# A change to a kernel

A Trainium2 kernel in Tile. Each change is traced through the code before it is run; then its result is given, and at the end why.

## The inputs

From the reference program:

~~~python
D_MODEL = 1024
BATCH = 1
SEQ = 256
DEPTH = 2
HEAD_DIM = 64
D_MIX = D_MODEL
N_HEADS_A = 4
N_HEADS_B = 4
N_HEADS_C = D_MIX // HEAD_DIM - N_HEADS_A - N_HEADS_B
ROPE_DIM = HEAD_DIM // 4
ROPE_THETA = 500000.0
MOBA_BLOCK = 256
MOBA_TOPK = 3
DSA_TOPK = 256
IDX_HEADS = 8
IDX_DIM = 64
Q_BLOCK = 128
D_FF = 2816
N_MOD = 9
RMS_EPS = 1e-6
NEG = -1e30
SPLIT_SIZES = (N_HEADS_A * HEAD_DIM, N_HEADS_A * HEAD_DIM, N_HEADS_A * HEAD_DIM,
               N_HEADS_B * HEAD_DIM, N_HEADS_B * HEAD_DIM, N_HEADS_B * HEAD_DIM,
               IDX_HEADS * IDX_DIM, IDX_DIM, IDX_HEADS,
               N_HEADS_C * HEAD_DIM, N_HEADS_C * HEAD_DIM, N_HEADS_C * HEAD_DIM)
D_IN = sum(SPLIT_SIZES)
DEPTH_2 = 4
N_MIXERS = 3
N_A = (DEPTH_2 + 2) // 3
N_B = (DEPTH_2 + 1) // 3
N_C = DEPTH_2 // 3
EPS = 1e-6
CONV_W = 4
N_MEM = 256
M_D_INNER = 2 * D_MODEL
M_HEAD_DIM = 64
M_HEADS = M_D_INNER // M_HEAD_DIM
M_GROUPS = 8
M_STATE = 128
M_IN = M_D_INNER + M_CONV_DIM + M_HEADS
def setup_inputs(seed=0):
    out = dict(first_inputs(seed))
    for name, value in second_inputs(seed + 1).items():
        if name != "x":
            out[name + "_2"] = value
    return out
def setup_inputs(seed=0):
    import zlib
    import numpy as np
    out = dict(_drawn_inputs(seed))
    spreads = {}
    factors = {'qk_g': 8.0,
     'out_g': 3.321,
     'ln_xattn_2': 8.0,
     'ln_mem_2': 8.0,
     'ln_ffn_2': 2.743,
     'm_conv_b_2': 6.522,
     'm_d_2': 4.96,
     'm_norm_w_2': 3.453,
     'h_lower_bounds_2': 8.0,
     'h_norm_w_2': 7.475,
     'g_a_log_2': 2.693,
     'g_norm_w_2': 8.0,
     'f_conv_b_2': 8.0}
    for name, (base, spread) in spreads.items():
        noise = np.random.default_rng([zlib.crc32(name.encode()), seed]).standard_normal(out[name].shape)
        drawn = base * np.exp(spread * noise) if base else spread * noise
        out[name] = __import__('jax').numpy.asarray(drawn.astype(out[name].dtype))
    for name, factor in factors.items():
        out[name] = (out[name] * factor).astype(out[name].dtype)
    return out
~~~

## The kernel

This version passes the check below. Parts that the changes do not touch are left out, as marked.

~~~python
from contextlib import ExitStack, contextmanager
import numpy as np
import concourse.bass as bass
import concourse.tile as tile
from concourse import mybir
F32 = mybir.dt.float32
F32R = mybir.dt.float32r
BF16 = mybir.dt.bfloat16
AF = mybir.ActivationFunctionType
OP = mybir.AluOpType
AX = mybir.AxisListType
PSUM = bass.MemoryType.PSUM
P = 128
T = 256
D = 1024
KC = D // P
# ... lines 17 to 34 left out
def _consts():
    i = np.arange(P)
    r, c = i[:, None], i[None, :]
    same = (r // 64) == (c // 64)
# ... lines 39 to 48 left out
    f = np.concatenate([np.asarray(m[k], np.float32) for k in CONSTS], axis=1)
    pos = np.arange(T, dtype=np.float32)
    inv = np.float32(500000.0) ** (-np.arange(0, 16, 2, dtype=np.float32) / np.float32(16))
    ang = pos[:, None] * inv[None, :].astype(np.float32)
    cos, sin = np.cos(ang).astype(np.float32), np.sin(ang).astype(np.float32)
    rope = np.concatenate([cos, cos, -sin, sin], axis=1).reshape(2, P, 32)
    rope = np.ascontiguousarray(rope.transpose(1, 0, 2)).reshape(P, 64)
    return np.ascontiguousarray(np.concatenate([f, rope], axis=1))
def _prepare(i):
    i = {k: np.ascontiguousarray(np.asarray(v)) for k, v in i.items()}
    def cols(a):
        return a.reshape(-1, P).T
    def pad(a):
        out = np.zeros((a.shape[0], P), a.dtype)
        out[:, : a.shape[1]] = a
        return out.T
    def pad32(a):
        out = np.zeros((a.shape[0], P), a.dtype)
        out[:, 32 : 32 + a.shape[1]] = a
        return out.T
    def up(w, order=None):
        lead, n = w.shape[:-2], w.shape[-1]
        w = w.reshape(-1, KC, P, n // P, P)
        if order is not None:
            w = w[:, :, :, order]
        nb = w.shape[3]
        w = w.reshape(-1, KC, P, nb // 2, 2 * P).transpose(0, 3, 2, 1, 4)
        return np.ascontiguousarray(w).reshape(*lead, nb // 2, P, KC * 2 * P)
    def down(w):
        lead, k = w.shape[:-2], w.shape[-2]
        w = w.reshape(-1, k // 256, 2, P, D).transpose(0, 1, 3, 2, 4)
        return np.ascontiguousarray(w).reshape(*lead, k // 256, P, 2 * D)
    def wide(w):
        lead, n = w.shape[:-2], w.shape[-1]
        w = w.reshape(-1, 2, 4, P, n).transpose(0, 1, 3, 2, 4)
        return np.ascontiguousarray(w).reshape(*lead, 2, P, 4 * n)
    def flat(w):
        lead, n = w.shape[:-2], w.shape[-1]
        w = w.reshape(-1, KC, P, n).transpose(0, 2, 1, 3)
        return np.ascontiguousarray(w).reshape(*lead, P, KC * n)
    o = {}
    o["xT"] = np.ascontiguousarray(i["x"][0].T.reshape(KC, P, T).transpose(1, 0, 2)).reshape(P, KC * T)
    o["memT"] = np.ascontiguousarray(i["mem_2"][0].T.reshape(KC, P, T).transpose(1, 0, 2)).reshape(P, KC * T)
    vec = {
# ... lines 93 to 96 left out
        "m_d": cols(np.repeat(i["m_d_2"], 64, axis=1)), "m_norm_w": cols(i["m_norm_w_2"]),
# ... lines 98 to 101 left out
    o["cols"] = np.ascontiguousarray(np.concatenate([vec[k] for k, _ in COLS], axis=1))
    assert o["cols"].shape == (P, NCOL)
    o["consts"] = _consts()
    o["qkg"] = np.ascontiguousarray(np.broadcast_to(i["qk_g"].reshape(1, -1), (P, DEPTH * 4 * 64)))
    w = i["w_ada"].reshape(DEPTH, D, 36, 2, P)
    o["ada"] = np.ascontiguousarray(w.transpose(0, 2, 4, 3, 1)).reshape(DEPTH, 36, P, 2 * D)
    o["crow"] = np.ascontiguousarray(np.broadcast_to(i["c"].reshape(1, D), (P, D)))
    o["w1"], o["w3"], o["w2"] = up(i["ffn_w1"]), up(i["ffn_w3"]), down(i["ffn_w2"])
    w = i["w_in"]
    seg = lambda a, b: w[..., a:b]
    o["wix1"] = wide(np.concatenate([seg(1536, 1792), seg(2112, 2120)], axis=-1))
    o["wix2"] = wide(np.concatenate([seg(1792, 2048), seg(2048, 2112)], axis=-1))
    o["wtok"] = up(np.concatenate([seg(0, 1536), seg(3144, 3656)], axis=-1))
    o["wqkc"] = up(seg(2120, 3144), [0, 4, 1, 5, 2, 6, 3, 7])
    o["wout"] = down(i["w_out"])
    o["xq"], o["xo"] = up(i["xa_q_2"]), down(i["xa_o_2"])
    w = i["xa_kv_2"]
    o["xk"] = up(w[..., :D])
    o["xv"] = up(w[..., D:])
    pad128 = lambda w: np.concatenate([w, np.zeros((*w.shape[:-1], P - w.shape[-1]), w.dtype)], axis=-1)
    w = i["m_in_w_2"]
    order = [b for g in range(8) for b in (16 + 2 * g, 17 + 2 * g, 32 + g, 40 + g, 2 * g, 2 * g + 1)]
    o["min"] = up(w[..., : 48 * P], order)
# ... lines 125 to 133 stand in the diff
    o["gin"] = up(w[..., : 48 * P], order)
    z16 = np.zeros((*w.shape[:-1], 16), w.dtype)
    o["gab"] = flat(pad128(np.concatenate([w[..., 6144:6160], z16, w[..., 6160:6176]], axis=-1)))
    o["gout"] = down(i["g_out_w_2"])
    w = i["f_up_2"]
    o["fg"], o["fu"], o["fd"] = up(w[..., :FF]), up(w[..., FF:]), down(i["f_down_2"])
    return o
def _shape_like(prepared):
    return {k: v.shape for k, v in prepared.items()}
class Normed:
    def __init__(self, net, e, sums, cols=False, out=None):
        self.net, self.e, self.sums, self.cols, self.out, self.r, self.then = net, e, sums, cols, out, None, None
    def finish(self):
        self.r = self.net.rstd(self.sums, self.cols, self.out)
        if self.then is not None:
            self.then()
class Net:
    def __init__(self, tc, a, out):
# ... lines 152 to 159 left out
        self.ps = pool("ps", 2, space=PSUM)
        self.dp = pool("dram", 1, space=bass.MemoryType.DRAM)
        self.side = []
        self.pieces, self.share, self.first, self.r0 = 2, 0, False, None
# ... lines 164 to 169 left out
        before = self.tp
# ... lines 171 to 177 left out
    def t(self, shape, tag, dtype=F32, bufs=None, pool=None):
        pool = pool or self.tp
        k = {} if bufs is None else {"bufs": bufs}
        return pool.tile(list(shape), dtype, tag=tag, name=self.name(tag), **k)
    def bank(self, tag, bufs):
        return self.ps.tile([P, 512], F32, tag=tag, name=self.name(tag), bufs=bufs)
    def acc_bank(self):
        return self.bank("acc", 4)
    def up_bank(self):
        return self.bank("up", 2)
    def ms_bank(self):
# ... lines 189 to 192 left out
    def split(self, src, hi, lo, engine=None):
        a = self.nc.scalar.activation(hi, src, AF.Copy)
        return a, (engine or self.nc.vector).tensor_tensor(lo, src, hi.bitcast(F32), op=OP.subtract)
    def slab(self, src, n=2048):
        w = self.t([P, 2048], "w", pool=self.wp)[:, :n]
        if not self.first:
            self.nc.sync.dma_start(w, src)
        hi = self.t([P, 2048], "wh", F32R, pool=self.sp)[:, :n]
        lo = self.t([P, 2048], "wl", F32R, pool=self.sp)[:, :n]
        m = n // self.pieces
        for k in range(0, n, m):
            if self.first:
                self.nc.sync.dma_start(w[:, k : k + m], src[:, k : k + m])
            e = self.nc.gpsimd if n - k <= self.share * m else self.nc.vector
            s = self.split(w[:, k : k + m], hi[:, k : k + m], lo[:, k : k + m], e)
# ... lines 208 to 211 left out
        return hi, lo
    def up_slab(self, src):
        h, l = self.slab(src)
        return h.rearrange("p (k n) -> p k n", k=KC), l.rearrange("p (k n) -> p k n", k=KC)
    def down_slab(self, src):
        h, l = self.slab(src)
        return h.rearrange("p (k n) -> p k n", k=2), l.rearrange("p (k n) -> p k n", k=2)
    def mm(self, out, lhsT, rhs, start, stop):
        self.link(self.nc.tensor.matmul(out, lhsT=lhsT, rhs=rhs, start=start, stop=stop, skip_group_check=True))
# ... lines 221 to 225 left out
    def chained(self):
        before, self.chain = self.chain, True
        yield
        self.chain = before
    def mm3(self, out, a, b, start, stop):
        self.mm(out, a[0], b[0], start, False)
        self.mm(out, a[0], b[1], False, False)
        self.mm(out, a[1], b[0], False, stop)
    def transpose(self, out, src, n=P):
        self.link(self.nc.tensor.transpose(out, src, self.ident[:n, :n]))
    def rsqrt(self, out, src, scale):
        self.act(out, src, AF.Ln, bias=self.eps, scale=scale)
        self.act(out, out, AF.Exp, scale=-0.5)
# ... lines 239 to 241 left out
        nc.vector.tensor_scalar(v, src, scale, EPS, op0=OP.mult, op1=OP.add)
# ... lines 243 to 261 left out
    def silu(self, out, src, bias=0.0):
        self.act(out, src, AF.Silu, bias=bias)
# ... lines 264 to 286 left out
        self.one = c.tile([P, 1], F32, name="one")
# ... lines 288 to 328 left out
        self.pieces = 2
# ... lines 330 to 347 left out
        for _ in range(n):
# ... lines 349 to 403 left out
    def parts_of(self, x, gain, eh, el, sums=True):
        nc, q = self.nc, None
        for n in range(KC):
            g = gain[:, n : n + 1]
            hi = eh[:, n, :T]
# ... lines 409 to 446 left out
    def scale(self, out, ps, r):
        n = out.shape[1]
        self.nc.vector.tensor_tensor(
            out, ps.rearrange("p (b t) -> p b t", b=n), r[:, :T].unsqueeze(1).to_broadcast([P, n, T]), op=OP.mult
        )
    def project(self, src, n, tag, bufs=2, bank=None):
        w = self.up_slab(src)
        ps = (bank or self.up_bank)()
        self.up_pair([ps[:, :T], ps[:, T:]], w, n)
        y = self.t([P, 2, T], tag, bufs=bufs)
        self.scale(y, ps, n.r)
        return y
    def accs(self):
        b = [self.acc_bank() for _ in range(4)]
        return [b[n // 2][:, (n % 2) * T : (n % 2 + 1) * T] for n in range(8)]
    def down_step(self, acc, w, j, g, first, last, banks=range(4)):
        for n in [2 * b + k for b in banks for k in range(2)]:
            c = slice(n * P, (n + 1) * P)
            self.mm3(acc[n], (w[0][:, j, c], w[1][:, j, c]), g, first and n % 2 == 0, last)
    def down_pair(self, acc, w, g, first, last):
        for banks in [range(b, b + 1) for b in range(4)] if last else [range(4)]:
            for j in range(2):
                self.down_step(acc, w, j, g(j), first and j == 0, last and j == 1, banks)
    def up_block(self, out, w, j, h, first, last=True):
        c = slice(j * P, (j + 1) * P)
        for k in range(KC):
            self.mm3(out, (w[0][:, k, c], w[1][:, k, c]), (h[0][:, k], h[1][:, k]), first and k == 0, last and k == KC - 1)
    def up_pair(self, out, w, n):
        if n.r is not None:
            for j in range(2):
                self.up_block(out[j], w, j, n.e, j == 0 or out[0].shape[-1] > T)
            return
        for high in (True, False):
            for k in range(KC):
                for j in range(2):
                    c = slice(j * P, (j + 1) * P)
                    if high:
                        self.mm(out[j], w[0][:, k, c], n.e[0][:, k], k == 0 and (j == 0 or out[0].shape[-1] > T), False)
                        self.mm(out[j], w[1][:, k, c], n.e[0][:, k], False, False)
                    else:
                        self.mm(out[j], w[0][:, k, c], n.e[1][:, k], False, k == KC - 1)
                if not high and k == 3:
                    with self.chained():
                        n.finish()
    def split_act(self, g, tag="g"):
        hi = self.t([P, T], tag + "h", F32R)
        lo = self.t([P, T], tag + "l", F32R)
        self.split(g, hi, lo)
        return hi, lo
    def residual(self, acc, gate=None):
        for n in range(8):
            if gate is None:
                self.nc.vector.tensor_tensor(self.x[:, n], acc[n], self.x[:, n], op=OP.add)
            else:
                self.nc.vector.scalar_tensor_tensor(
                    self.x[:, n], acc[n], gate[:, n : n + 1], self.x[:, n], op0=OP.mult, op1=OP.add
                )
    def glu(self, part, down, side):
        ns = FF // 256
        prev = acc = None
        def step(s, g):
            w = self.down_slab(down[s])
            self.down_pair(acc, w, lambda j: [x[:, j * T : (j + 1) * T] for x in g], s == 0, s == ns - 1)
        for s in range(ns):
            g = self.t([P, 2, T], "g")
            part(s, g)
            gs = [self.t([P, 512], "g" + x, F32R) for x in "hl"]
            self.split(g.rearrange("p b t -> p (b t)"), *gs)
            if s == 0:
                acc = self.accs()
            else:
                step(s - 1, prev)
            prev = gs
            side(s)
        step(ns - 1, prev)
        return acc
    def swiglu(self, l, i):
# ... lines 524 to 526 left out
        def part(s, g):
            s1 = self.t([P, 2, T], "s1")
            if s == 0:
                ps = [self.acc_bank() for _ in range(4)]
                for k, x in enumerate((w1, w3)):
                    w = self.up_slab(x[0])
                    self.up_pair([b[:, : T + 2] for b in ps[2 * k : 2 * k + 2]], w, e)
# ... lines 534 to 536 left out
                for j in range(4):
                    self.scale(y[:, j : j + 1], ps[j][:, :T], e.r)
                    nc.vector.tensor_copy(c[:, j : j + 1], ps[j][:, T : T + 1])
                for j in range(2):
                    self.silu(s1[:, j], y[:, j], c[:, j : j + 1])
                    nc.vector.scalar_tensor_tensor(
                        g[:, j], y[:, 2 + j], c[:, 2 + j : 3 + j], s1[:, j], op0=OP.add, op1=OP.mult
                    )
                return
            ps = []
            for x in (w1, w3):
                w = self.up_slab(x[s])
                ps.append(self.up_bank())
                self.up_block(ps[-1][:, :T], w, 0, h, True)
                self.up_block(ps[-1][:, T:], w, 1, h, False)
            ps = [x.rearrange("p (b t) -> p b t", b=2) for x in ps]
            self.silu(s1, ps[0])
            nc.vector.tensor_tensor(g, ps[1], s1, op=OP.mult)
        acc = self.glu(part, a["w2"][l, i], lambda s: self.run_side(1 + s % 2))
        self.residual(acc, self.mod_gate(l, 2 * i, 0.5))
    def proj_tokens(self, name, l, n, h):
        return self.proj_tokens_from(self.a[name][l], n, h)
# ... lines 559 to 567 stand in the diff
            c = slice(t * P, (t + 1) * P)
            for k in range(4):
                kk = 4 * q + k
                self.mm3(ps[t], (h[0][:, kk, c], h[1][:, kk, c]), (wh[:, k], wl[:, k]), kk == 0, kk == KC - 1)
    def rotate(self, q, t=None):
        nc = self.nc
        if t is not None:
            q = q.unsqueeze(1)
        z, n = q.shape[1:3]
        ro = self.rope if t is None else self.rope[:, t : t + 1]
        bc = lambda a, b: ro[:, :, a:b].unsqueeze(2).to_broadcast([P, z, n, b - a])
        u = self.t([P, 8, 16], "ropeu")[:, : z * n].rearrange("p (z n) d -> p z n d", z=z)
        v = self.t([P, 8, 16], "ropev")[:, : z * n].rearrange("p (z n) d -> p z n d", z=z)
        nc.vector.tensor_tensor(u, q[:, :, :, 0:16], bc(0, 16), op=OP.mult)
        nc.vector.tensor_tensor(v[:, :, :, 0:8], q[:, :, :, 8:16], bc(16, 24), op=OP.mult)
        nc.vector.tensor_tensor(v[:, :, :, 8:16], q[:, :, :, 0:8], bc(24, 32), op=OP.mult)
        nc.vector.tensor_tensor(q[:, :, :, 0:16], u, v, op=OP.add)
    def tok_slab(self, l, n, h, out):
        ps = self.up_bank()
        self.proj_pair(ps, self.up_slab(self.a["wtok"][l, n]), h)
        self.nc.scalar.activation(out, ps.rearrange("p (t n) -> p t n", t=2), AF.Copy)
    def qk_heads(self, l, n, k, h, dst):
# ... lines 590 to 595 left out
        nc.vector.tensor_reduce(ss, sq.rearrange("p t (h d) -> p (t h) d", d=64), axis=AX.X, op=OP.add)
# ... lines 597 to 603 left out
        tr = self.acc_bank()
        for b in range(2):
            for t in range(2):
                c = (2 * b + t) * P
                self.transpose(tr[:, c : c + P], q[:, t, b * P : (b + 1) * P])
        nc.scalar.activation(dst, tr.rearrange("p (b t) -> p b t", b=2), AF.Copy)
    def indexer(self, l, h):
# ... lines 611 to 614 left out
        for part in range(2):
            ps = self.proj_tokens(("wix1", "wix2")[part], l, (264, 320)[part], h)
            for t in range(2):
                n = 4 + 2 * part
                q = self.t([P, 6, 64], "qi")
                nc.scalar.activation(
                    q[:, 0 : 4 + part], ps[t][:, 0 : 64 * (4 + part)].rearrange("p (h d) -> p h d", d=64), AF.Copy
                )
                if part == 0:
                    nc.scalar.activation(wi[:, t], ps[t][:, 256:264], AF.Copy)
                else:
                    nc.scalar.activation(q[:, 5], ps[t][:, 256:320], AF.Copy)
                self.rotate(q[:, :n], t)
                tr = self.ms_bank()
                qf = q.rearrange("p h d -> p (h d)")
                for b in range(2 + part):
                    self.transpose(tr[:, b * P : (b + 1) * P], qf[:, b * P : (b + 1) * P])
                nc.scalar.activation(
                    qiT[:, 2 * part : 2 * part + 2, t * P : (t + 1) * P],
                    tr[:, 0 : 2 * P].rearrange("p (b t) -> p b t", b=2), AF.Copy,
                )
                if part:
                    nc.scalar.activation(kiT[:, t * P : (t + 1) * P], tr[:, 2 * P : 3 * P], AF.Copy)
        sc = self.t([P, 384], "isc", bufs=1)
        for j in range(8):
            o = 64 * (j % 2)
            lg = self.acc_bank()
# ... lines 642 to 645 left out
            for t, s in enumerate((slice(0, 128), slice(128, 384))):
                if j == 0:
                    nc.vector.tensor_scalar(sc[:, s], r[:, s], wi[:, t, j : j + 1], None, op0=OP.mult)
                else:
                    nc.vector.scalar_tensor_tensor(
                        sc[:, s], r[:, s], wi[:, t, j : j + 1], sc[:, s], op0=OP.mult, op1=OP.add
                    )
        bias = self.t([P, 384], "selb", BF16, bufs=1)
        for t, s in enumerate((slice(0, 128), slice(128, 384))):
# ... lines 655 to 659 left out
            for _ in range(8):
# ... lines 661 to 668 left out
    def softmax_head(self, qk, j, v, out, bias=None):
# ... lines 670 to 696 left out
        tr = s
# ... lines 698 to 713 left out
        self.act(e, e, AF.Exp, scale=-1.0)
# ... lines 715 to 726 left out
        ps = bank[:, :T]
# ... lines 728 to 736 left out
    def attention(self, l):
# ... lines 738 to 740 left out
        for p in range(2):
            w = self.up_slab(a["wqkc"][l, p])
            q = self.t([P, 2, T], "qkc")
            c = self.t([P, 2], "qkcs")
            ps = [self.acc_bank() for _ in range(2)]
            self.up_pair([b[:, : T + 2] for b in ps], w, e)
            for j in range(2):
                self.scale(q[:, j : j + 1], ps[j][:, :T], e.r)
                nc.vector.tensor_copy(c[:, j : j + 1], ps[j][:, T : T + 1])
                nc.gpsimd.tensor_scalar(q[:, j], q[:, j], c[:, j : j + 1], (0.125, 1.0)[j], op0=OP.add, op1=OP.mult)
            qkc.append(q)
# ... lines 752 to 754 left out
    def attention_heads(self, l, h, qkc):
# ... lines 756 to 760 left out
        for z in range(2):
# ... lines 762 to 770 left out
            for p in range(2):
                o = self.ms_bank()
                for j in range(2):
                    hd = 2 * p + j
                    self.softmax_head(
                        qk, hd, v[:, :, hd * 64 : hd * 64 + 64], o[64 * j : 64 * j + 64, :T], bias if z else None
                    )
                self.head_norm(o, l, 2 * z + p, oh, ol)
        for p in range(4):
            if p < 2:
                q = qkc[p]
            else:
                w = self.up_slab(a["wqkc"][l, p])
                qk = self.up_bank()
                self.up_block(qk[:, :T], w, 0, h, True)
                self.up_block(qk[:, T:], w, 1, h, False)
                q = self.t([P, 2, T], "qkd")
                nc.scalar.activation(q[:, 0], qk[:, :T], AF.Copy, scale=0.125)
                nc.scalar.activation(q[:, 1], qk[:, T:], AF.Copy)
            o = self.ms_bank()
            for j in range(2):
                hd = 2 * p + j
                r = slice(64 * j, 64 * j + 64)
                self.stick_head(q[r, 0], q[r, 1], vc[:, :, hd * 64 : hd * 64 + 64], o[r, :T])
            self.head_norm(o, l, 4 + p, oh, ol)
            self.run_side(2)
        self.out_proj(a["wout"][l], oh, ol, 4, self.mod_gate(l, 1, 1.0))
    def mem_load(self):
        m = self.t([P, KC, T], "mem", bufs=1)
        src = self.a["memT"].rearrange("p (k t) -> p k t", k=KC)
        for k in range(0, KC, 2):
            self.nc.sync.dma_start(m[:, k : k + 2], src[:, k : k + 2])
        return m
    def kv(self, i, m=None):
        nc, a = self.nc, self.a
        e = [self.t([P, KC, T], "m" + k, F32R, bufs=b) for k, b in (("h", 2), ("l", 1))]
        m = self.mem_load() if m is None else m
        n = Normed(self, e, self.parts_of(m, self.col("ln_mem", 8 * i, 8), *e, self.memr is None), True, self.memr_tile)
        n.r = self.memr
        for s in range(4):
            w = self.up_slab(a["xk"][i, s])
            ps = self.up_bank()
            self.up_pair([ps[:, :T], ps[:, T:]], w, n)
            self.memr = r = n.r
            k = self.t([P, 2, T], "kvo")
            self.scale(k, ps, r)
            nc.sync.dma_start(self.keys[i][:, s * 512 : (s + 1) * 512], k.rearrange("p b t -> p (b t)"))
            yield
        for s in range(4):
            ps = self.up_bank()
            self.proj_pair(ps, self.up_slab(a["xv"][i, s]), e)
            v = self.t([P, 2, T], "kvo")
            for t in range(2):
                nc.scalar.activation(v[:, t], ps[:, t * T : (t + 1) * T], AF.Copy, scale=r[:, T + t : T + t + 1])
            nc.sync.dma_start(self.values[i].rearrange("p (t d) -> p t d", t=2)[:, :, s * T : (s + 1) * T], v)
# ... lines 826 to 837 stand in the diff
        v = self.t([P, 2, D], "vm", bufs=1)
        nc.sync.dma_start(kT, self.keys[i].rearrange("p (k t) -> p k t", k=KC))
        nc.sync.dma_start(v, self.values[i].rearrange("p (t d) -> p t d", t=2))
        n = self.norm(self.col("ln_xattn", 8 * i, 8))
        oh = self.t([P, 8, T], "xoh", F32R, bufs=1)
        ol = self.t([P, 8, T], "xol", F32R, bufs=1)
        self.pieces = 4
        with self.chained():
            heads = [self.cross_head(hd, kT, v, n, a["xq"][i, hd], oh, ol) for hd in range(4)]
            def go(*hs):
                for h in hs:
                    next(heads[h], None)
            go(0, 0, 1, 1, 0, 2, 2, 0, 1, 3, 0, 3, 1, 2)
            acc = self.accs()
            w = [self.down_slab(a["xo"][i, s]) for s in range(2)]
            def down(s, j):
                self.down_step(acc, w[s], j, (oh[:, 2 * s + j], ol[:, 2 * s + j]), s == 0 and j == 0, False)
# ... lines 855 to 862 left out
            w.append(self.down_slab(a["xo"][i, 2]))
# ... lines 864 to 866 left out
            w = self.down_slab(a["xo"][i, 3])
            self.down_pair(acc, w, lambda j: (oh[:, 6 + j], ol[:, 6 + j]), False, True)
            self.residual(acc)
        self.pieces = 2
    def cross_head(self, hd, kT, v, n, src, oh, ol):
        nc = self.nc
        kv = []
        for x, tag in ((kT[:, 2 * hd : 2 * hd + 2], "xk"), (v[:, :, hd * T : (hd + 1) * T], "xv")):
            hi, lo = (self.t([P, 2, T], tag + k, F32R) for k in "hl")
            nc.scalar.activation(hi, x, AF.Copy)
            nc.gpsimd.tensor_tensor(lo, x, hi.bitcast(F32), op=OP.subtract)
            kv.append((hi, lo))
        (kh, kl), (vh, vl) = kv
        w = self.up_slab(src)
        ps = self.up_bank()
        if n.r is None:
            self.up_pair([ps[:, :T], ps[:, T:]], w, n)
            yield
        else:
            self.up_block(ps[:, :T], w, 0, n.e, True)
            yield
            self.up_block(ps[:, T:], w, 1, n.e, False)
        q = self.t([P, 2, T], "xq")
        self.scale(q, ps, n.r)
# ... lines 891 to 893 left out
        bank = (self.acc_bank if hd < 2 else self.up_bank)()
        s = bank.rearrange("p (t m) -> p t m", t=2)
        for t in range(2):
            c = slice(t * P, (t + 1) * P)
            for b in range(2):
                self.mm3(
# ... lines 900 to 903 left out
        nc.vector.tensor_reduce(m, s, axis=AX.X, op=OP.max)
# ... lines 905 to 908 left out
        for t in range(2):
            self.act(e[:, t], s[:, t], AF.Exp, bias=nm[:, t : t + 1], scale=0.0625, accum_out=l[:, t : t + 1])
# ... lines 911 to 921 left out
        o = self.ms_bank()
        for b in range(2):
            c = slice(b * P, (b + 1) * P)
            for mb in range(2):
                self.mm3(
# ... lines 927 to 929 left out
        k = slice(2 * hd, 2 * hd + 2)
        self.split(o.rearrange("p (b t) -> p b t", b=2), oh[:, k], ol[:, k])
    def softplus(self, out, v, bias, n, tag):
# ... lines 933 to 936 left out
        self.act(e, e, AF.Exp, scale=-1.0)
        self.act(e, e, AF.Ln, bias=self.one[:n])
        nc.vector.scalar_tensor_tensor(out, out, 0.0, e, op0=OP.max, op1=OP.add)
    def mamba(self, i):
# ... lines 941 to 944 left out
        ps = self.up_bank()[:, :T]
# ... lines 946 to 954 left out
        tr = self.ms_bank()
# ... lines 956 to 968 left out
        at = self.t([32, T], "mat", bufs=1)
# ... lines 970 to 976 left out
        yh = self.t([P, 16, T], "myh", F32R, bufs=1)
        yl = self.t([P, 16, T], "myl", F32R, bufs=1)
# ... lines 979 to 981 left out
        with self.chained():
            for g in range(8):
                u = []
                steps = self.mamba_group(ia, g, v, tail, dk, ns, ad, mask, yh, yl)
                for k in range(3):
                    if g < 7:
                        u.append(self.mamba_project(ia, g + 1, k, n))
                    r = next(steps)
                v, tail = u, r
        tail()
        self.out_proj(a["mout"][ia], yh, yl, 8)
    def out_proj(self, w, gh, gl, n, gate=None):
        acc = self.accs()
        for s in range(n):
            ws = self.down_slab(w[s])
            self.down_pair(acc, ws, lambda j: (gh[:, 2 * s + j], gl[:, 2 * s + j]), s == 0, s == n - 1)
        self.residual(acc, gate)
    def mamba_project(self, ia, g, k, n):
        y = self.project(self.a["min"][ia, 3 * g + k], n, ("mps", "mps", "mz")[k], bank=(self.up_bank, self.acc_bank)[k % 2])
# ... lines 1001 to 1009 left out
    def mamba_group(self, ia, g, v, tail, dk, ns, ad, mask, yh, yl):
# ... lines 1011 to 1014 left out
        for y in v:
            self.silu(y, y)
        tr = self.ms_bank()
        for t in range(2):
            for b in range(2):
                k = t * 256 + b * P
                self.transpose(tr[:, k : k + P], x[:, b, t * P : (t + 1) * P])
        xd = self.t([P, 2, 4, 64], "mxd")
        nc.vector.tensor_tensor(
            xd, tr.rearrange("p (t h d) -> p t h d", t=2, h=4),
            dk[:, :, 4 * g : 4 * g + 4].unsqueeze(3).to_broadcast([P, 2, 4, 64]), op=OP.mult,
        )
        cb = self.ms_bank()
# ... lines 1028 to 1031 left out
        if tail is not None:
            tail()
        y = self.t([P, 2, T], "my")
        yp = self.acc_bank()
        ms = []
        for k in range(4):
            hd = 4 * g + k
            m = self.t([P, 384], "mm", bufs=4)
            nc.vector.tensor_scalar(m[:, :T], d[:, k], ns[:, 0, hd : hd + 1], 0.0, op0=OP.add, op1=OP.min)
            nc.vector.tensor_scalar(m[:, T:], d[:, k, P:], ns[:, 1, hd : hd + 1], 0.0, op0=OP.add, op1=OP.min)
            self.act(m, m, AF.Exp)
            nc.vector.tensor_tensor(m, m, cbs, op=OP.mult)
            ms.append(m)
# ... lines 1045 to 1054 left out
        nc.vector.tensor_tensor(y, yp.rearrange("p (b t) -> p b t", b=2), x, op=OP.add)
# ... lines 1056 to 1058 left out
        nc.gpsimd.tensor_tensor(sq[:, 0], sq[:, 0], sq[:, 1], op=OP.add)
        def finish():
            ss = self.ms_bank()[:, :T]
            self.mm(ss, self.ones, sq[:, 0], True, True)
            r = self.t([P, T], "rstd", pool=self.hp, bufs=2)
            self.rsqrt(r, ss, 1.0 / 256)
            for b in range(2):
                f = self.t([P, T], "hy", pool=self.hp, bufs=2)
                k = 2 * g + b
                nc.vector.scalar_tensor_tensor(
                    f, y[:, b], self.col("m_norm_w", ia * 16 + k), r, op0=OP.mult, op1=OP.mult
                )
                self.split(f, yh[:, k], yl[:, k])
        yield finish
    def hgrn(self, i):
        nc, a = self.nc, self.a
        n = self.norm(self.col("ln_mix", 8 * i, 8), True)
        lbs = self.col("h_lb", 0, 32).rearrange("p (l n) -> p l n", l=DEPTH2)
        mx = self.t([P, 8], "lbm", bufs=1)
        nc.vector.tensor_tensor(mx, lbs[:, 0], lbs[:, 1], op=OP.max)
        for l in range(2, DEPTH2):
            nc.vector.tensor_tensor(mx, mx, lbs[:, l], op=OP.max)
        le = self.t([P, DEPTH2, 8], "lbe", bufs=1)
        nc.vector.tensor_tensor(le, lbs, mx.unsqueeze(1).to_broadcast([P, DEPTH2, 8]), op=OP.subtract)
        self.act(le, le, AF.Exp)
        den = self.t([P, 8], "lbd", bufs=1)
        nc.vector.tensor_reduce(den, le.rearrange("p l n -> p n l"), axis=AX.X, op=OP.add)
        nc.vector.reciprocal(den, den)
        lb = self.t([P, 8], "lb", bufs=1)
        nc.vector.tensor_reduce(lb, le[:, 1 : i + 1].rearrange("p l n -> p n l"), axis=AX.X, op=OP.add)
# ... lines 1089 to 1122 stand in the diff
        self.act(n2, e, AF.Ln, bias=self.one)
# ... lines 1124 to 1139 stand in the diff
        g4 = gc.rearrange("p (h c t) -> p h c t", h=2, t=64)
        n4 = n1.rearrange("p (h c t) -> p h c t", h=2, t=64)
        nc.vector.tensor_copy(r, g4[:, :, 0:3, 63])
# ... lines 1143 to 1168 stand in the diff
            self.mm(am[:, c], ks[:, c], qs[:, c], False, True)
        att = zeroed[:, 0].rearrange("p (h t s) -> p h t s", h=2, t=2)
# ... lines 1171 to 1213 stand in the diff
        d = {
            "pt": self.t([P, 32, P], "gpt", bufs=1),
            "gk": self.t([P, 2, 48], "ggk", bufs=1),
            "beta": self.t([P, 2, 16], "gbeta", bufs=1),
            "bend": self.t([P, 16], "gbend", bufs=1),
            "eg": self.t([P, 32], "geg", bufs=1),
            "rec": self.dp.tile([8, P, 8, P], F32, name="grec"),
        }
        self.pieces = 4
        with self.chained(), self.phase("gvalues"):
            self.gp = self.tp
            vt, z = {}, {}
            keys = [self.gdn_key(n, h, d) for n in range(8)]
            values = [self.gdn_value(n, h, vt, z) for n in range(16)]
            half = self.gdn_halves(keys, values)
            with self.phase("gkeys"):
                self.share = 1
                gates = self.gdn_gates(h, d)
                turns = {1: [gates], 4: [gates], 5: [gates]}
                for n in range(0, 8, 2):
                    for k, g in ((6, n), (6, n + 1), (8, n), (9, n + 1)):
                        turns.setdefault(2 * n + k, []).append(keys[g])
                for k in range(22):
                    next(half)
                    for g in turns.get(k, []):
                        next(g, None)
            self.share = 3
            with self.phase("gsolve"):
                for k, _ in enumerate(self.gdn_solve(d)):
                    if k % 2:
                        next(half)
                for _ in range(6):
                    next(half)
            self.share = 1
            with self.phase("gcombine"):
                pool = self.tp
                groups = [self.gdn_combine(d, q, pool) for q in range(8)]
                for _ in range(5):
                    for q in groups[:4]:
                        next(q)
                    next(half, None)
                for _ in half:
                    pass
                with self.phase("gheads"):
                    acc, w, y = None, None, {}
                    heads = [self.gdn_head(n, vt, z, d, y) for n in range(16)]
                    for k in range(39):
                        for n in range(max(0, (k - 4) // 2), min(15, k // 2) + 1):
                            next(heads[n], None)
                        if k < 5:
                            for q in groups[4:]:
                                next(q)
                        if k >= 7:
                            n, q = divmod(k - 7, 2)
                            if k == 7:
                                acc = self.accs()
                            if q == 0 and n % 2 == 0:
                                w = self.down_slab(a["gout"][0, n // 2])
                            self.down_step(acc, w, n % 2, y[n], n == 0, n == 15, range(2 * q, 2 * q + 2))
                    self.residual(acc)
        self.pieces, self.share = 2, 0
    def gdn_halves(self, keys, values):
        turned = []
        for g in (keys, values):
            for n in range(0, len(g), 2):
                a, b = g[n : n + 2]
                next(a)
                yield
                next(a)
                yield
                next(b)
                for x in turned:
                    next(x, None)
                yield
                next(b)
                next(a)
                next(b)
                turned = [a, b] if g is values else []
                yield
        for x in turned:
            next(x, None)
        yield
    def gdn_project(self, src, h):
        w = self.up_slab(src)
        ps = self.up_bank()
        if h.r is None:
            self.up_pair([ps[:, :T], ps[:, T:]], w, h)
            yield
        else:
            self.up_block(ps[:, :T], w, 0, h.e, True)
            yield
            self.up_block(ps[:, T:], w, 1, h.e, False)
        y = self.t([P, 2, T], "gpr", pool=self.gp)
        self.scale(y, ps, h.r)
        return y
    def gdn_gates(self, h, d):
        nc = self.nc
        w = [x.rearrange("p (k n) -> p k n", k=KC) for x in self.slab(self.a["gab"][0], KC * P)]
        ps = self.up_bank()[:, :T]
# ... lines 1313 to 1319 left out
        self.act(e, e, AF.Exp, scale=-1.0)
# ... lines 1321 to 1326 left out
        tr = self.ms_bank()
# ... lines 1328 to 1333 left out
        nc.vector.tensor_scalar(beta, beta, 1e35, 1.0, op0=OP.min, op1=OP.add)
# ... lines 1335 to 1342 left out
    def gdn_key(self, n, h, d):
# ... lines 1344 to 1363 left out
        hd = slice(2 * n, 2 * n + 2)
# ... lines 1365 to 1381 left out
        tr = self.ms_bank()
# ... lines 1383 to 1427 left out
    def gdn_combine(self, d, q, pool):
# ... lines 1429 to 1434 left out
        at = self.t([P, 4, P], "gat", bufs=4, pool=pool)
# ... lines 1436 to 1440 left out
        pairs = [(blk(2 * z), blk(2 * z + 1)) for z in range(2)]
# ... lines 1442 to 1444 left out
        for _, rj in pairs:
# ... lines 1446 to 1457 left out
        lo, up = slice(0, 64), slice(64, 128)
# ... lines 1459 to 1467 left out
    def gdn_value(self, n, h, vt, zs):
# ... lines 1469 to 1477 left out
        tr = self.ms_bank()[:, :T]
# ... lines 1479 to 1483 left out
    def gdn_head(self, n, vts, zs, d, out):
# ... lines 1485 to 1490 left out
        att, q1 = rec[:, 2 * (n % 2) : 2 * (n % 2) + 2], rec[:, 4 + n % 2]
# ... lines 1492 to 1504 left out
        st = self.t([P, P], "gst")
# ... lines 1506 to 1527 left out
    def conv(self, ps, name, k0, width, nblk, blk, out, bias=None):
# ... lines 1529 to 1538 left out
    def conv_glu(self, i, more=False):
        a = self.a
        n = self.norm(self.col("ln_ffn", 8 * i, 8))
        def part(s, g):
            gate = self.project(a["fg"][i, s], n, "fgs")
            up = self.project(a["fu"][i, s], n, "fus")
# ... lines 1545 to 1627 left out
~~~

## The check

Each version is built for the chip and then run in the instruction-level simulator with its race detector on. The run must end, and the outputs must be finite and agree with the reference within bounds. A version can fail by a data race, a semaphore race, a deadlock, NaN or inf, wrong values, a read of memory that it has not written, or a refusal by the build. The simulator fills memory that was never written with NaN and refuses most reads of bytes that still belong to an earlier tile. Tile gives a tile its slot at its first write; tiles of one tag take their slots in the order in which the code first writes them, while other ready work may be reordered; a deadlock over slots is found when the kernel is built. The race detector takes semaphore waits and drains, with what follows from them, as order. Queue order serves between TensorE's matmuls and transposes, except in the row-tile case below; on another engine it does not order a compute instruction's write after an earlier compute instruction's read, whatever the distance. It also counts as data races, when nothing orders them, two engines on one PSUM bank and 32-partition quadrant, reads included; two matmuls from different row tiles of one tiling mode into one bank and quadrant; and two Pool instructions in which different Q7 cores both read or both write the same 16 partitions, the cores being counted from each operand's start partition. A wait on an engine's compute instruction covers its earlier compute instructions. Most reads of SBUF or PSUM bytes last written under another tensor's name are refused, padding included.

## Change 1, to the kernel above

~~~diff
--- before.py
+++ after.py
@@ -125,9 +125,8 @@
     o["mdt"] = flat(pad128(w[..., 48 * P :]))
     o["mout"] = down(i["m_out_w_2"])
     w = i["h_in_w_2"]
-    order = [b for p in range(4) for b in (8 + 2 * p, 9 + 2 * p, 2 * p, 2 * p + 1, 24 + 2 * p, 25 + 2 * p)]
+    order = [8 * k + 2 * p + j for p in range(4) for k in (1, 0, 3, 2) for j in range(2)]
     o["hin"] = up(w, order)
-    o["hi"] = np.ascontiguousarray(np.stack([wide(w[..., 2 * D + 512 * n : 2 * D + 512 * n + 512]) for n in range(2)], axis=1))
     o["hout"] = down(i["h_out_w_2"])
     w = i["g_in_w_2"]
     order = [b for n in range(8) for b in (8 + n, n)] + [b for n in range(16) for b in (16 + n, 32 + n)]
@@ -559,9 +558,9 @@
     def proj_tokens_from(self, src, n, h):
         ps = [self.up_bank()[:, :n] for _ in range(2)]
         for q in range(2):
-            self.proj_half(ps, src, n, h, q)
+            self.wide_half(ps, src, n, h, q)
         return ps
-    def proj_half(self, ps, src, n, h, q):
+    def wide_half(self, ps, src, n, h, q):
         w = self.slab(src[q], 4 * n)
         wh, wl = (v.rearrange("p (k n) -> p k n", k=4) for v in w)
         for t in range(2):
@@ -826,12 +825,14 @@
             yield
     def proj_pair(self, ps, w, h):
         for t in range(2):
-            c = slice(t * P, (t + 1) * P)
-            for k in range(KC):
-                self.mm3(
-                    ps[:, t * T : (t + 1) * T], (h[0][:, k, c], h[1][:, k, c]), (w[0][:, k], w[1][:, k]),
-                    t == 0 and k == 0, k == KC - 1,
-                )
+            self.proj_half(ps, w, h, t)
+    def proj_half(self, ps, w, h, t):
+        c = slice(t * P, (t + 1) * P)
+        for k in range(KC):
+            self.mm3(
+                ps[:, t * T : (t + 1) * T], (h[0][:, k, c], h[1][:, k, c]), (w[0][:, k], w[1][:, k]),
+                t == 0 and k == 0, k == KC - 1,
+            )
     def cross(self, i):
         nc, a = self.nc, self.a
         kT = self.t([P, KC, T], "kT", bufs=1)
@@ -1089,34 +1090,56 @@
         nc.vector.tensor_tensor(lb, lb, den, op=OP.mult)
         ln1 = self.t([P, 8], "lbn", bufs=1)
         self.act(ln1, lb, AF.Ln, bias=self.one, scale=-1.0)
-        v = self.t([P, 2, D], "hv", bufs=1)
-        for k in range(2):
-            ps = self.proj_tokens_from(a["hi"][0, k], 512, n.e)
-            if k == 0:
-                n.finish()
-            for t in range(2):
-                nc.scalar.activation(
-                    v[:, t, 512 * k : 512 * k + 512], ps[t], AF.Copy, scale=n.r[:, T + t : T + t + 1]
-                )
-        att = []
-        for k in range(2):
-            z = self.t([P, 4, 512], f"hz{k}", bufs=1)
-            nc.gpsimd.memset(z, 0.0)
-            att.append(z)
+        zeroed = self.t([P, 4, 512], "hz", bufs=1)
+        nc.gpsimd.memset(zeroed, 0.0)
         yh = self.t([P, 8, T], "hyh", F32R, bufs=1)
         yl = self.t([P, 8, T], "hyl", F32R, bufs=1)
-        for p in range(4):
-            self.hgrn_pair(p, n, lb, ln1, v, att[p % 2], yh, yl)
-        self.out_proj(a["hout"][0], yh, yl, 4)
-    def hgrn_pair(self, p, n, lb, ln1, v, zeroed, yh, yl):
+        self.pieces, self.share = 4, 1
+        with self.chained():
+            pairs = [self.hgrn_pair(p, n, lb, ln1, zeroed, yh, yl) for p in range(4)]
+            turns = {}
+            for p in range(4):
+                for k in (3, 4, 6, 7, 8, 10, 11):
+                    turns.setdefault(8 * p + k, []).append(pairs[p])
+            acc = w = None
+            for k in range(40):
+                if k < 32:
+                    next(pairs[k // 8])
+                else:
+                    s, j = divmod(k - 32, 2)
+                    if k == 32:
+                        acc = self.accs()
+                    if j == 0:
+                        w = self.down_slab(a["hout"][0, s])
+                    if s < 3:
+                        self.down_step(acc, w, j, (yh[:, 2 * s + j], yl[:, 2 * s + j]), k == 32, False)
+                    elif j:
+                        self.down_pair(acc, w, lambda j: (yh[:, 2 * s + j], yl[:, 2 * s + j]), False, True)
+                for g in turns.get(k, []):
+                    next(g)
+            self.residual(acc)
+        self.pieces, self.share = 2, 0
+    def hgrn_project(self, src, n, tag, bufs):
+        w = self.up_slab(src)
+        ps = self.up_bank()
+        if n.r is None:
+            self.up_pair([ps[:, :T], ps[:, T:]], w, n)
+            yield
+        else:
+            self.up_block(ps[:, :T], w, 0, n.e, True)
+            yield
+            self.up_block(ps[:, T:], w, 1, n.e, False)
+        y = self.t([P, 2, T], tag, bufs=bufs)
+        self.scale(y, ps, n.r)
+        return y.rearrange("p b t -> p (b t)")
+    def hgrn_pair(self, p, n, lb, ln1, zeroed, yh, yl):
         nc, a = self.nc, self.a
-        two = lambda x: x.rearrange("p (h t) -> p h t", h=2)
-        proj = lambda s, tag, bufs=2: self.project(a["hin"][0, 3 * p + s], n, tag, bufs).rearrange("p b t -> p (b t)")
-        f = proj(0, "hf", 1)
-        e = self.t([P, 512], "he")
+        src = lambda k: a["hin"][0, 4 * p + k]
+        f = yield from self.hgrn_project(src(0), n, "hf", 1)
+        e = self.t([P, 512], "he", bufs=1)
         self.act(e, f, AF.Exp, scale=-1.0)
-        nc.gpsimd.tensor_scalar(e, e, 1e35, 0.0, op0=OP.min, op1=OP.max)
-        n1, n2 = self.t([P, 512], "hn1"), self.t([P, 512], "hn2")
+        nc.vector.tensor_scalar(e, e, 1e35, 0.0, op0=OP.min, op1=OP.max)
+        n1, n2 = self.t([P, 512], "hn1", bufs=1), self.t([P, 512], "hn2", bufs=1)
         for j in range(2):
             s = slice(j * T, (j + 1) * T)
             self.act(n1[:, s], e[:, s], AF.Ln, bias=self.one, scale=lb[:, 2 * p + j : 2 * p + j + 1])
@@ -1124,16 +1147,23 @@
         nc.vector.tensor_tensor(n1, n1, n2, op=OP.subtract)
         u = n2
         nc.vector.scalar_tensor_tensor(u, f, -1.0, n2, op0=OP.mult, op1=OP.subtract)
+        yield
+        qc = yield from self.hgrn_project(src(1), n, "hqc", 2)
+        yield
         tr = self.ms_bank()
         for b in range(4):
             self.transpose(tr[:, b * P : (b + 1) * P], n1[:, b * P : (b + 1) * P])
-        lt = self.t([P, 512], "hlt")
+        lt = self.t([P, 512], "hlt", bufs=1)
         nc.scalar.activation(lt, tr, AF.Copy)
+        yield
+        gs = self.hgrn_project(src(2), n, "hg", 2)
+        next(gs)
+        yield
         gc = self.acc_bank()
         for b in range(4):
             c = slice(b * P, (b + 1) * P)
             self.mm(gc[:, c], lt[:, c], self.ctri64, b == 0, True)
-        e1 = self.t([P, 512], "he1")
+        e1 = self.t([P, 512], "he1", bufs=1)
         self.act(e1, gc, AF.Exp)
         nc.vector.tensor_tensor(u, u, gc, op=OP.subtract)
         r = self.t([P, 2, 3], "hr")
@@ -1143,26 +1173,40 @@
         nc.vector.tensor_tensor(r, r, g4[:, :, 1:4, 0], op=OP.subtract)
         nc.vector.tensor_tensor(r, r, n4[:, :, 1:4, 0], op=OP.add)
         self.act(r, r, AF.Exp)
-        kc = self.t([P, 512], "hkc")
+        kc = self.t([P, 512], "hkc", bufs=1)
         for j in range(2):
             s = slice(j * T, (j + 1) * T)
             self.act(kc[:, s], u[:, s], AF.Exp, bias=ln1[:, 2 * p + j : 2 * p + j + 1])
-        qc = proj(1, "hqc")
+        yield
+        try:
+            next(gs)
+        except StopIteration as x:
+            gs = x.value
         self.silu(qc, qc)
+        self.silu(gs, gs)
         nc.vector.scalar_tensor_tensor(qc, qc, 128**-0.5, e1, op0=OP.mult, op1=OP.mult)
-        gs = proj(2, "hg")
-        self.silu(gs, gs)
+        yield
+        w = self.up_slab(src(3))
+        ps = self.up_bank()
+        self.proj_half(ps, w, n.e, 0)
+        yield
         tr = self.ms_bank()
         for b in range(4):
             self.transpose(tr[:, b * P : (b + 1) * P], kc[:, b * P : (b + 1) * P])
-        kt = self.t([P, 2, 2, P], "hkt")
-        nc.vector.tensor_copy(kt, tr.rearrange("p (h t k) -> p h t k", h=2, t=2))
-        am = self.acc_bank()
+        kt = self.t([P, 2, 2, P], "hkt", bufs=1)
+        nc.scalar.activation(kt, tr.rearrange("p (h t k) -> p h t k", h=2, t=2), AF.Copy)
         kf, ks, qs = (zeroed[:, 1 + k] for k in range(3))
         half = lambda x, k: x.rearrange("p (c z s) -> p c z s", z=2, s=32)[:, :, k]
         nc.vector.tensor_copy(half(kf, 0), half(kc, 0))
         nc.vector.tensor_copy(half(ks, 1), half(kc, 1))
         nc.vector.tensor_copy(half(qs, 1), half(qc, 1))
+        yield
+        self.proj_half(ps, w, n.e, 1)
+        v = self.t([P, 2, T], "hv")
+        for t in range(2):
+            nc.scalar.activation(v[:, t], ps[:, t * T : (t + 1) * T], AF.Copy, scale=n.r[:, T + t : T + t + 1])
+        yield
+        am = (self.acc_bank if p < 3 else self.up_bank)()
         for b in range(4):
             c = slice(b * P, (b + 1) * P)
             self.mm(am[:, c], kf[:, c], qc[:, c], b == 0, False)
@@ -1171,43 +1215,48 @@
         mask = self.tri64.bitcast(mybir.dt.uint32)
         for b in range(4):
             nc.vector.copy_predicated(att[:, b // 2, b % 2], mask, am[:, b * P : (b + 1) * P])
-        o = self.acc_bank()
+        yield
+        ups = [(self.acc_bank if p < 3 else self.ms_bank)() for _ in range(2)]
+        up = [x.rearrange("p (h v) -> p h v", h=2) for x in (ups[0][:, :T], ups[1][:, :T], ups[0][:, T:])]
+        for c in range(3):
+            rows = slice(64 * (c % 2), 64 * (c % 2) + 64)
+            for j in range(2):
+                self.mm(up[c][:, j], kt[rows, j, c // 2], v[rows, c // 2, j * P : (j + 1) * P], j == 0 and c < 2, True)
+        o = (self.acc_bank if p < 3 else self.up_bank)()
         for j in range(2):
-            hd = 2 * p + j
             for t in range(2):
                 self.mm(
-                    o[:, j * T + t * P : j * T + (t + 1) * P], v[:, t, hd * P : (hd + 1) * P], att[:, j, t],
+                    o[:, j * T + t * P : j * T + (t + 1) * P], v[:, t, j * P : (j + 1) * P], att[:, j, t],
                     j == 0 and t == 0, False,
                 )
-        st = None
+        st = []
         for c in range(3):
-            rows = slice(64 * (c % 2), 64 * (c % 2) + 64)
-            up = self.acc_bank()[:, :256].rearrange("p (h v) -> p h v", h=2)
-            for j in range(2):
-                hd = 2 * p + j
-                self.mm(up[:, j], kt[rows, j, c // 2], v[rows, c // 2, hd * P : (hd + 1) * P], j == 0, True)
-            s = self.t([P, 2, P], "hs")
+            s = self.t([P, 2, P], "hs", bufs=3)
             rb = r[:, :, c : c + 1].to_broadcast([P, 2, P])
-            if st is None:
-                nc.vector.tensor_tensor(s, up, rb, op=OP.mult)
+            if c == 0:
+                nc.vector.tensor_tensor(s, up[c], rb, op=OP.mult)
             else:
-                nc.vector.tensor_tensor(s, up, st, op=OP.add)
-                nc.gpsimd.tensor_tensor(s, s, rb, op=OP.mult)
-            st = s
+                nc.vector.tensor_tensor(s, up[c], st[-1], op=OP.add)
+                nc.vector.tensor_tensor(s, s, rb, op=OP.mult)
+            st.append(s)
+        yield
+        for c in range(3):
             for j in range(2):
                 k = j * T + (c + 1) * 64
-                self.mm(o[:, k : k + 64], s[:, j], qc[:, k : k + 64], False, c == 2)
+                self.mm(o[:, k : k + 64], st[c][:, j], qc[:, k : k + 64], False, c == 2)
         sq = self.t([P, 2, T], "nsq", pool=self.hp, bufs=2).rearrange("p b t -> p (b t)")
         nc.scalar.activation(sq, o, AF.Square)
+        yield
         ss = self.ms_bank()
         self.mm(ss, self.ones, sq, True, True)
-        rs = self.t([P, 512], "hrs")
+        rs = self.t([P, 512], "hrs", bufs=1)
         self.rsqrt(rs, ss, 1.0 / P)
         y = rs
         nc.vector.scalar_tensor_tensor(y, o, self.col("h_norm_w"), rs, op0=OP.mult, op1=OP.mult)
         nc.gpsimd.tensor_tensor(y, y, gs, op=OP.mult)
         k = slice(2 * p, 2 * p + 2)
         self.split(y.rearrange("p (h t) -> p h t", h=2), yh[:, k], yl[:, k])
+        yield
     def gdn(self, i):
         nc, a = self.nc, self.a
         h = self.norm(self.col("ln_mix", 8 * i, 8))
~~~

### Trace

1. Hunks in order.
- Hunk 1: `order` for `hin` becomes 32 blocks and the `hi` array goes.
- Hunk 2: the old `proj_half` becomes `wide_half`.
- Hunk 3: `proj_pair` is cut into two calls of a new `proj_half(ps, w, h, t)`.
- Hunk 4: `hgrn` drops the `hv` of [P,2,1024] and one `hz`, makes four generators driven by a 40-step loop, and folds in the output projection. `hgrn_project` is new. Tags `he`, `hn1`, `hn2` get `bufs=1`.
- Hunk 5: yields, `hlt`, `he1` single, `gs` started early.
- Hunk 6: `hkc`, `hkt` single, `kt` copied on ScalarE, `v` per pair, `am` in `up` for pair 3.
- Hunk 7: state updates share two banks (`ups`), `hs` has 3 buffers, `o` moves to `up` for pair 3, `hrs` single.

2. Weight order. `[8 * k + 2 * p + j for p in range(4) for k in (1, 0, 3, 2) for j in range(2)]` gives p=0: 8,9,0,1,24,25,16,17; p=3: 14,15,6,7,30,31,22,23. The old list had f at 8+2p, q at 2p, g at 24+2p; those stay as slabs 4p, 4p+1, 4p+2. The value part was columns `2 * D + ...`, block 16 onward, so slab 4p+3 holds blocks 16+2p and 17+2p, heads 2p and 2p+1. `up` makes 32/2 = 16 slabs and `src(k)` reaches 4*3+3 = 15. Indices agree.

3. Names. `wide_half` has its caller in `proj_tokens_from`; `proj_pair` calls the new `proj_half`. No other printed line uses the old signature or `a["hi"]`; left-out lines cannot be examined. `two`, `proj` and `hd` vanish from `hgrn_pair`, and its whole body is visible: no use remains.

4. Does the number of `next` calls match the yields? Yields in a pair: inside f (1), after `u` (2), inside qc (3), after qc (4), after `lt` (5), after `next(gs)` (6), after `kc` (7), after the silu stage (8), after half 0 (9), after the copies (10), after `v` (11), after `att` (12), after `st` (13), after `sq` (14), last (15). Calls: 8 from `next(pairs[k // 8])` plus 7 from `turns`, 15. No `StopIteration` escapes, and the tail runs. The inner `next(gs)` has one yield, then returns, which the `except` catches with `x.value`.

5. Timetable, local k: 0:1, 1:2, 2:3, 3:4 and 5, 4:6 and 7, 5:8, 6:9 and 10, 7:11 and 12, 8:13, 10:14, 11:15. At k=11 of pair p the main call runs stage 4 of pair p+1, then `turns` runs p's 15 before the neighbour's stage 5, since p was appended first.

6. Is `n.r` set before use? Pair 0's first project finds `n.r is None` and takes `up_pair`, which at `k == 3` of the low pass calls `n.finish()`. After that `scale(y, ps, n.r)` runs. Later projects take `up_block`. `n.r[:, T + t]` is read in stage 11, with the norm built with `True` as before. The operand `n.e[0][:, k]` matches the T-wide output, as the old `up_block` calls already used it.

7. Flags in the projections. `up_pair` on one bank: start only at k=0, j=0, so j=1 finds its bits clear and overwrites. In the split value projection, `t == 0 and k == 0` is the only start; half 1 comes a stage later into the other 256 columns of the same bank, whose bits the first start cleared. In between, stage 10 goes to an `ms` bank. The sum is right.

8. State banks. `up[0]` is bank 0 columns 0..255, `up[1]` bank 1, `up[2]` bank 0 columns 256..511. Starts: c=0 j=0 and c=1 j=0 only; c=2 has `c < 2` false. As the Trainium skill's PSUM page says, a start clears the whole 2 KiB bank's bits, so c=2 overwrites. Had c=2 started, data would still survive; nothing accumulates there.
Row tiles: c=0 rows 0..63, c=1 rows 64..127, c=2 rows 0..63. Bank 0 receives only the low row tile, bank 1 only the high one. So the conflict between row tiles is avoided within a pair; across pairs a slot is handed on only after VectorE has read the earlier tile.

9. `o`: start at j=0,t=0, three more regions overwrite, then stage 14 adds `st[c]` into chunk c+1 for both heads: columns 64, 128, 192 and 320, 384, 448. No other start touches that bank between stages 13 and 14. Three `st` tiles live at once, and `hs` has `bufs=3`.

10. Slots of `acc` (4): gc0 0, am0 1, ups 2 and 3, o0 0 (gc0 is last read in stage 7), gc1 1, am1 2, ups1 3 and 0 (o0's last read is at k=11, ups1 come at k=16), o1 1. Pair 3 takes only gc3, so `accs()` at k=32 needs four banks, with o2 finished at k=27 and gc3 at k=28. Then pair 3's stage 13, issued after the first `down_step`, takes two `ms` and one `up`. A plain acc choice would have blocked there; the `p < 3` tests avoid it.
`up` (2): f, q, g, v each finish before the next begins; am3 at k=31, o3 at k=32, then none. `ms`: tr at 30, ups3 at 32, ss at 35, the first ups already read. No cycle.

11. Single buffers under interleaving. n1: written k=1, last read through `n4` at k=4, next pair writes at k=9. `lt` 3 to 4, `e1` 4 to 5, `kc` 4 to 6, `kt` 6 to 8 against 14, `hrs` in one stage. `qc` 3 to 10 against 11, two slots; `gs` 5 to 11 against 13, two slots. In every case the last read precedes the next first write in code order.

12. The single `zeroed`. Pair p writes kf, ks, qs at k=6, reads them at 7; `att` is written at 7 and read at 8. Pair p+1 writes at 14 and 15. Each pair overwrites the same half and mask positions, so the zeros from `memset` persist. Tile orders the write after the reads.

13. Output projection. k=32, 33 use yh 0,1; 34, 35 use 2,3; 36, 37 use 4,5 (pair 2 ended at k=27); k=38 only loads the slab, k=39 runs `down_pair` on 6,7, written at k=35. `first` is true only at k=32, covering all four banks; 33 accumulates. The lambda's `s` is 3 when used.

14. Operands. `kt` on ScalarE reads PSUM and writes SBUF. The GpSimd work that moved (`e` clamp, `s` scaling) now sits on VectorE; `up[c]` is its only PSUM input. The slab split with `share = 1` puts one 512-column piece on GpSimd, SBUF only, start partition 0. Space falls: `hv` and `hz` shrink, many tags go single.

15. Weighing. No step ends in a fault. The riskiest access is `up[2]` sharing a bank with `up[0]`, closed by `rows = slice(64 * (c % 2), ...)` giving both the same row tile and by `j == 0 and c < 2`. Next is the bank supply at k=32, closed by the `p < 3` choices. What remains is left-out code, such as `link` and `rstd`. The forecast is a pass.

Verdict before the run: it passes the check (chance of passing: 88 in 100).

### Result

The version passed the check.

## Why change 1 passed

A near version failed with a data race:

~~~text
PsumBankConflict: PSUM bank conflict (core 0): PE WRITE(acc2359_20140) and the earlier PE WRITE(acc2359_20140) both use PSUM bank 4, partitions 0-31, and nothing orders them: the earlier instruction is PE instruction #13701 and engine PE is only synchronized with PE instructions through #13667. PSUM collision: two Tensor Engine matmuls from different row tiles (stationary operands at SBUF partitions 0 and 64, tiling mode 64x128) write the same PSUM bank quadrant (partitions 0-127 and 0-127) without ordering. The PE array runs different row tiles of one tiling mode concurrently; on trn2 this is NRT error 1004 (PSUM_COLLISION) at 4 or more fp32 columns per matmul and silently wrong sums at 1-2 [cut]
~~~

From that version to this one:

~~~diff
--- before.py
+++ after.py
@@ -1218,9 +1218,9 @@
         yield
         ups = [(self.acc_bank if p < 3 else self.ms_bank)() for _ in range(2)]
-        up = [x.rearrange("p (h v) -> p h v", h=2) for x in (ups[0][:, :T], ups[0][:, T:], ups[1][:, :T])]
+        up = [x.rearrange("p (h v) -> p h v", h=2) for x in (ups[0][:, :T], ups[1][:, :T], ups[0][:, T:])]
         for c in range(3):
             rows = slice(64 * (c % 2), 64 * (c % 2) + 64)
             for j in range(2):
-                self.mm(up[c][:, j], kt[rows, j, c // 2], v[rows, c // 2, j * P : (j + 1) * P], j == 0 and c != 1, True)
+                self.mm(up[c][:, j], kt[rows, j, c // 2], v[rows, c // 2, j * P : (j + 1) * P], j == 0 and c < 2, True)
         o = (self.acc_bank if p < 3 else self.up_bank)()
         for j in range(2):
~~~

Each of the four pairs adds three state updates. `rows = slice(64 * (c % 2), 64 * (c % 2) + 64)` starts c=0 and c=2 at partition 0 and c=1 at 64, so c=1 is in another row tile. Three updates of 256 fp32 columns must fit in two banks of 512, so one bank is shared.

The printed line sets `up` to `ups[0][:, :T], ups[1][:, :T], ups[0][:, T:]`: the sharers are c=0 and c=2, same row tile, and c=1 is alone. The near version put c=0 and c=1 in `ups[0]`. Its message reports exactly that: stationary operands at partitions 0 and 64, tiling mode 64x128, one bank, nothing ordering them.

The deciding rule is on the PSUM page and in the message: row tiles of one tiling mode must not write one bank and quadrant unordered, and queue order does not serve there. The chip raises error 1004 at 4 or more fp32 columns; these matmuls write 128.

The start flag moves with the layout: `j == 0 and c < 2` clears each bank once, and c=2 finds its bits clear and overwrites. The kernel before the change gave every c its own `acc_bank()`, which kept the row tiles apart.

The trace in hindsight. The forecast was right. Step 8 decided it: it computed rows 0..63, 64..127, 0..63, matched them to the banks and named the conflict that the near version met. No step fails on a point that the verdict needs, but two are worded wrongly. Step 7 puts half 1 a stage later, while it comes two stages later, in 11 after 9. Step 14 calls `up[c]` the only PSUM input, while the moved clamp and `s` scaling read no PSUM and other VectorE lines read `gc`, `am` and `o` there. Recounted: 15 yields against 8+7 calls, 16 slabs, `kc` and `kt` lifetimes, and the bank supply at k=32 all hold. The pass settles the doubts about slots in step 10 and single buffers in step 11 as far as build and simulator go; the chip was not run. Steps 3 and 15 lean on left-out code, `link` and `rstd` among it, and say so. Step 10's particular slot numbers are an assumption about which free slot is taken, though its supply count does not need them.

To carry over. When matmuls of one tiling mode with stationary operands at different start partitions are packed into fewer PSUM banks and nothing orders them, list each one's row tile beside its bank and quadrant and let only the same row tile share a bank and quadrant; then recheck that the start flag covers each bank.
